# A change to a kernel

A Trainium2 kernel in Tile. Each change is traced through the code before it is run; then its result is given, and at the end why.

## The inputs

From the reference program:

~~~python
D_MODEL = 1024
BATCH = 1
SEQ = 512
DEPTH = 1
CHUNK = 64
D_MIX = D_MODEL
HEAD_DIM = 64
ATT_WIDTH = 3 * D_MIX // 8
ATT_HEADS = ATT_WIDTH // HEAD_DIM
ATT_PAST_CHUNKS = 8
ATT_BAND = (ATT_PAST_CHUNKS + 1) * CHUNK
REL_CLIP = 128
ML_WIDTH = 3 * D_MIX // 8
ML_HEADS = ML_WIDTH // HEAD_DIM
CONV_WIDTH = 4
GLA_WIDTH = D_MIX - ATT_WIDTH - ML_WIDTH
GLA_HEADS = 4
GLA_DV = GLA_WIDTH // GLA_HEADS
GLA_DK = GLA_DV // 2
GLA_KW = GLA_HEADS * GLA_DK
GLA_RANK = 16
GLA_TAU = 16.0
IN_SPLITS = (ATT_WIDTH, ATT_WIDTH, ATT_WIDTH, ATT_WIDTH,
             ML_WIDTH, ML_WIDTH, ML_WIDTH, ML_WIDTH, ML_HEADS, ML_HEADS, ML_WIDTH,
             GLA_KW, GLA_KW, GLA_WIDTH, GLA_RANK, GLA_WIDTH)
D_IN = sum(IN_SPLITS)
EPS = 1e-6
NEG = -1e30
MLA_HEADS = 8
QK_NOPE_DIM = 64
QK_ROPE_DIM = 32
QK_HEAD_DIM = QK_NOPE_DIM + QK_ROPE_DIM
V_HEAD_DIM = 64
Q_LORA_RANK = 256
KV_LORA_RANK = 128
ROPE_THETA = 10000.0
Q_BLOCK = 128
MLA_OUT = MLA_HEADS * V_HEAD_DIM
RWKV_HEADS = 8
def setup_inputs(seed=0):
    out = dict(first_inputs(seed))
    for name, value in second_inputs(seed + 1).items():
        if name != "x":
            out[name + "_2"] = value
    return out
def setup_inputs(seed=0):
    import zlib
    import numpy as np
    out = dict(_drawn_inputs(seed))
    spreads = {}
    factors = {'b_alpha': 2.772,
     'rel_bias': 7.004,
     'q_norm_g_2': 3.966,
     'kv_norm_g_2': 3.301,
     'mla_out_g_2': 4.472,
     'rwkv_w2_2': 8.0,
     'rwkv_a0_2': 4.002,
     'rwkv_a2_2': 4.034,
     'rwkv_k_k_2': 8.0,
     'rwkv_k_a_2': 5.991,
     'rwkv_gn_g_2': 6.605,
     'rwkv_gn_b_2': 7.302,
     'router_b_2': 3.964,
     'exp_b1_2': 8.0,
     'exp_b2_2': 6.427,
     'ln2_g_2': 2.809,
     'ln2_b_2': 2.863}
    for name, (base, spread) in spreads.items():
        noise = np.random.default_rng([zlib.crc32(name.encode()), seed]).standard_normal(out[name].shape)
        drawn = base * np.exp(spread * noise) if base else spread * noise
        out[name] = __import__('jax').numpy.asarray(drawn.astype(out[name].dtype))
    for name, factor in factors.items():
        out[name] = (out[name] * factor).astype(out[name].dtype)
    return out
~~~

## The kernel

This version passes the check below. Parts that the changes do not touch are left out, as marked.

~~~python
import numpy as np
from contextlib import ExitStack
from types import SimpleNamespace
import concourse.bass as bass
from concourse import mybir
F32 = mybir.dt.float32
F32R = mybir.dt.float32r
I32 = mybir.dt.int32
U32 = mybir.dt.uint32
U8 = mybir.dt.uint8
AF = mybir.ActivationFunctionType
OP = mybir.AluOpType
AX = mybir.AxisListType
PSUM = bass.MemoryType.PSUM
P = 128
S = 512
# ... lines 17 to 19 left out
KD = D // P
# ... lines 21 to 25 left out
TOPK = 4
# ... lines 27 to 29 left out
PLACES = [0] + [r for pair in zip(range(17, E), range(2, 17)) for r in pair]
# ... lines 31 to 51 left out
def constants():
# ... lines 53 to 56 left out
    pairs = lambda s: ((t // s % 2 == 0) & (u // s == t // s + 1)).astype(np.float32)
    half = lambda m, s, j: m.reshape(P, 64 // s, 2, s)[:, :, j].reshape(P, 64)
    gm = [half(pairs(s), s, 1) for s in LEVELS]
# ... lines 60 to 71 left out
    for n, sz in enumerate((16, 32)):
        xy[:, 2 * n + 1] = half(pairs(sz), sz, 1)
        xy[:, 2 * n] = half(pairs(sz).T, sz, 0)
# ... lines 75 to 84 left out
    c["bd2"] = np.kron(np.eye(2), np.ones((64, 64))).astype(np.float32)
# ... lines 86 to 91 left out
class K:
    def __init__(self, tc, nc, I, ctx):
        self.tc, self.nc, self.I, self.ctx = tc, nc, I, ctx
        self.uid = 0
    def pool(self, name, bufs=1, space=None, ctx=None, side=None):
# ... lines 97 to 102 left out
    def t(self, pool, shape, dt=F32, tag=None, bufs=None):
        self.uid += 1
        kw = {}
        if tag is not None:
            kw["tag"] = tag
        if bufs is not None:
            kw["bufs"] = bufs
        return pool.tile(list(shape), dt, name=f"{tag or 't'}_{self.uid}", **kw)
    def unit(self, src, nk, n, parts=None, after=(), gain=None):
        nc = self.nc
        assert nk * n <= self.usize
        raw = self.t(self.rawp, [P, self.usize], tag="raw")
# ... lines 115 to 121 left out
        hi, lo = parts
        with ExitStack() as order:
            for ins in after:
                order.enter_context(self.tc.issue_after(ins))
# ... lines 126 to 136 left out
    def stream(self, ctx, usize, raw, hi, lo, side="right"):
# ... lines 138 to 142 left out
def setup(k, ctx):
    nc, I = k.nc, k.I
# ... lines 145 to 156 left out
    k.ones = k.t(cp, [P, P], tag="ones")
    nc.vector.memset(k.ones, 1.0)
def transpose_split(k, psp, src, nk, hi, lo, scale=None, src_tag=None):
    nc = k.nc
    for kk in range(nk):
        ps = k.t(psp, [P, S], tag="ps")
# ... lines 163 to 165 left out
def evac_split(k, ps, hi, lo, sc=None):
# ... lines 167 to 171 left out
        nc.scalar.activation(hi, ps, AF.Identity, scale=sc)
        nc.vector.scalar_tensor_tensor(out=lo, in0=ps, scalar=sc, in1=hi.bitcast(F32), op0=OP.mult, op1=OP.subtract)
def block1(k):
    nc, I, tc = k.nc, k.I, k.tc
    st = ExitStack()
    with st:
# ... lines 178 to 186 left out
        with body:
            hp = k.pool("hn1", 1, None, body)
            hh = k.t(hp, [P, KD, S], F32R, tag="hh")
            hl = k.t(hp, [P, KD, S], F32R, tag="hl")
            with k.tc.tile_pool(name="x1", bufs=1) as xp:
# ... lines 192 to 198 left out
                for _ in range(WARM):
                    nc.tensor.matmul(warm[:, :P], k.ones, k.ones, start=True, stop=True)
# ... lines 201 to 209 left out
                transpose_split(k, psp, lambda t, kk: x[:, t, kk * P:(kk + 1) * P], KD, hh, hl,
# ... lines 211 to 215 left out
            def proj_T_pieces(c0, n, evac):
                nf = n // P
                us = [k.unit(w[:, i * 4:(i + 1) * 4, c0:c0 + n], 4, n) for i in range(2)]
                pss = [k.t(mmp, [P, S], tag="mm") for _ in range(nf)]
                for i, (uh, ul) in enumerate(us):
                    for f in range(nf):
                        for j in range(4):
                            kk = i * 4 + j
                            fs = slice(f * P, (f + 1) * P)
                            k.mm3(pss[f], uh[:, j, fs], ul[:, j, fs], hh[:, kk], hl[:, kk], kk == 0, kk == KD - 1)
# ... lines 226 to 237 left out
            def proj_tok_pieces(c0, n, evac):
# ... lines 239 to 242 left out
                pss = [k.t(mmp, [P, S], tag="mm") for _ in range(NT)]
                for i, (uh, ul) in enumerate(us):
                    for t in range(NT):
                        for j in range(kc):
                            kk = i * kc + j
                            ts = slice(t * P, (t + 1) * P)
                            k.mm3(pss[t][:, :n], hh[:, kk, ts], hl[:, kk, ts], uh[:, j], ul[:, j], kk == 0, kk == KD - 1)
# ... lines 250 to 257 left out
            with ExitStack() as c2:
                more = attention_inputs(k, a, proj_T_pieces, proj_tok_pieces, ap[0])
                gla(k, proj_T, proj_tok, psp, psb, y, c2, more)
                run_all(more)
# ... lines 262 to 306 left out
        pss = [k.t(mmp, [P, S], tag="mm") for _ in range(NT)]
# ... lines 308 to 318 left out
        pss = [k.t(mmp, [P, S], tag="mm") for _ in range(NT)]
# ... lines 320 to 330 left out
    k.nc.scalar.activation(th, ps, AF.Tanh, scale=0.5)
# ... lines 332 to 342 left out
def gla(k, proj_T, proj_tok, psp, psb, y, ctx, more):
    nc, I = k.nc, k.I
# ... lines 345 to 354 left out
        raw = k.t(mp, [P, nm], tag="raw")
# ... lines 356 to 435 left out
    together([levels()], more, FILL)
# ... lines 437 to 494 left out
                nc.vector.tensor_mul(sq, sq, h3(gain))
                nc.vector.scalar_tensor_tensor(out=h3(out[:, t]), in0=h3(G[:, t]), scalar=1.0, in1=sq, op0=OP.add, op1=OP.mult)
    return apply
def mlstm(k, proj_T, proj_tok, psp, psb, y, mp, mw, more, step, early):
    nc, I = k.nc, k.I
    gctx = ExitStack()
    tp = k.pool("mlt", 1, None, gctx)
    gate = k.t(mp, [P, NT, 38], tag="gate")
    nc.gpsimd.memset(gate, 0.0)
    A = y[:, :, 384:768]
    v = k.t(mp, [P, NT, 6, 65], tag="v")
    nc.gpsimd.memset(v, 1.0)
    gg = k.t(mp, [P, 384], tag="gg")
    nc.scalar.dma_start(gg, I["rv"][0:1, RV["ml_g"]].to_broadcast([P, 384]))
    nsel = k.t(mp, [38, 6, P], F32R, tag="nsel")
    nc.vector.scalar_tensor_tensor(
        out=nsel, in0=k.ident[0:38, 0:6].unsqueeze(2).to_broadcast([38, 6, P]), scalar=-1.0,
        in1=k.ident[0:38, 32:38].unsqueeze(2).to_broadcast([38, 6, P]), op0=OP.mult, op1=OP.subtract)
    def ev_o(t, ps):
        nc.scalar.copy(gate[:, t, 0:6], ps[:, 384:390])
        nc.scalar.copy(gate[:, t, 32:38], ps[:, 390:396])
        nc.scalar.activation(A[:, t], ps[:, :384], AF.Tanh, scale=0.5)
    proj_tok(2688, 396, ev_o)
    pg = k.t(psb, [P, S], tag="ps")
    for t in range(NT):
        nc.tensor.transpose(pg[:38, t * P:(t + 1) * P], gate[:, t], k.ident)
    lf = k.t(tp, [6, S], tag="lf")
    log_sigmoid(k, tp, lf, pg[32:38], S, slice(32, 38), k.pv[32:38, PV["bf"]])
    zero = k.t(mw, [P, S], tag="Dt")[0:6]
    nc.vector.memset(zero, 0.0)
    F = k.t(tp, [6, S], tag="F")
    nc.vector.tensor_tensor_scan(out=F, data0=lf, data1=zero, initial=0.0, op0=OP.add, op1=OP.add)
    um = k.t(tp, [38, S], tag="um")
    nc.gpsimd.memset(um, 0.0)
    M = k.t(tp, [P, S], tag="ls_a")[0:38]
    nc.gpsimd.memset(M, 0.0)
    nc.vector.scalar_tensor_tensor(out=um[0:6], in0=pg[0:6], scalar=k.pv[0:6, PV["bi"]], in1=F, op0=OP.add, op1=OP.subtract)
    nc.vector.tensor_tensor_scan(out=M[0:6], data0=um[0:6], data1=um[0:6], initial=0.0, op0=OP.max, op1=OP.max)
    nc.vector.tensor_add(um[32:38], F, M[0:6])
    Mr = k.t(mp, [38, S], F32R, tag="M")
    nc.vector.tensor_copy(Mr, M)
    nc.vector.tensor_sub(Mr[32:38], M[0:6], Mr[0:6])
    pu = k.t(psb, [P, S], tag="ps")
    for t in range(NT):
        nc.tensor.transpose(pu[:, t * 38:(t + 1) * 38], um[:, t * P:(t + 1) * P], k.ident[:38, :38])
    uT = k.t(mp, [P, NT, 38], tag="uT")
    nc.vector.tensor_copy(uT, pu[:, :NT * 38].rearrange("p (t n) -> p t n", t=NT))
    em = k.t(mp, [P, NT, 6], tag="em")
    nc.scalar.activation(em, uT[:, :, 32:38], AF.Exp, scale=-1.0)
    gctx.close()
    cw = k.t(mp, [P, 24], tag="cw")
    nc.vector.tensor_scalar_mul(cw, k.pv[:, PV["conv"]], 0.5)
    qk = k.t(mp, [P, 6, S], tag="qk")
    def conv(f0):
        def ev(f, ps):
            f = f0 + f
            c = k.t(mw, [P, S], tag="cv")
            th = k.t(mw, [P, S], tag="Dt")
            nc.scalar.activation(c, ps, AF.Identity, scale=cw[:, f * 4 + 3:f * 4 + 4])
            for j in (2, 1, 0):
                d = 3 - j
                nc.vector.scalar_tensor_tensor(out=c[:, d:], in0=ps[:, :S - d], scalar=cw[:, f * 4 + j:f * 4 + j + 1],
                                               in1=c[:, d:], op0=OP.mult, op1=OP.add)
            nc.scalar.activation(th, c, AF.Tanh)
            nc.vector.scalar_tensor_tensor(out=qk[:, f], in0=th, scalar=1.0, in1=c, op0=OP.add, op1=OP.mult)
        return ev
    for i in range(3):
        proj_T(1536 + 256 * i, 256, conv(2 * i))
    def ev_v(t, ps):
        nc.scalar.copy(v[:, t, :, 0:64], ps[:, :384].rearrange("p (h d) -> p h d", h=6))
    proj_tok(2304, 384, ev_v)
    num = k.t(mp, [P, NT, 6, 65], tag="num")
    pctx = ExitStack()
    pp = k.pool("mlp", 1, None, pctx)
    def pair(m):
        hh = (2 * m, 2 * m + 1)
        pm = []
        for h in hh:
            pm.append(k.t(psp, [P, S], tag="ps"))
            nc.tensor.matmul(pm[-1], nsel[:, h], Mr, start=True, stop=True)
# ... lines 575 to 581 stand in the diff
                                        base=0, channel_multiplier=-1)
            pss = [k.t(p_, [P, S], tag="ps") for p_ in (psp, psb)]
            for a, ps in enumerate(pss):
# ... lines 585 to 595 stand in the diff
                for j in range(i + 1):
                    nc.tensor.matmul(po[:, i * 65:(i + 1) * 65], sd[a][j][:, (i - j) * P:(i - j + 1) * P], v[:, j, h],
                                     start=j == 0, stop=j == i)
# ... lines 599 to 608 stand in the diff
    nc.vector.scalar_tensor_tensor(out=rden, in0=num[:, :, :, 64], scalar=-1.0, in1=num[:, :, :, 64], op0=OP.mult, op1=OP.max)
    nc.vector.tensor_max(rden, rden, em)
    nc.vector.reciprocal(rden, rden)
    nc.vector.tensor_scalar_mul(gg, gg, 0.25)
    norm = head_norm(k, mw, num[:, :, :, 0:64], rden.rearrange("p t h -> p (t h)"), A, A, 6, gg)
    early(3084, 384)
    norm()
    def ev_g(t, ps):
        B = k.t(mw, [P, S], tag="cv")[:, :384]
        silu2(k, mw, B, ps[:, :384], 384, "Dt")
        nc.vector.tensor_mul(A[:, t], A[:, t], B)
    proj_tok(3084, 384, ev_g)
def attention_inputs(k, a, proj_T_pieces, proj_tok_pieces, ap):
    nc, I = k.nc, k.I
    qk = a.qk = k.t(ap, [P, 6, S], tag="qk")
    v = a.v = k.t(ap, [P, NT, 384], tag="v")
    bias = a.bias = k.t(ap, [P, 6, S], tag="bias")
    nc.scalar.dma_start(bias, I["relx"])
    for h in range(6):
        nc.gpsimd.memset(bias[0:64, h, S - 64:], NEG)
    def ev(f0):
        def e(f, ps):
            if f0 + f < 3:
                nc.scalar.mul(qk[:, f0 + f], ps, 0.125)
            else:
                nc.scalar.copy(qk[:, f0 + f], ps)
        return e
    for i in range(3):
        yield from proj_T_pieces(256 * i, 256, ev(2 * i))
    def ev_v(t, ps):
        nc.scalar.copy(v[:, t], ps[:, :384])
    yield from proj_tok_pieces(768, 384, ev_v)
def attention(k, a, psp, y, aw, step):
    nc = k.nc
    qk, v, bias = a.qk, a.v, a.bias
    def scores(i, m):
        pss = [k.t(psp, [P, S], tag="ps") for _ in range(2)]
        for a, ps in enumerate(pss):
            hs = slice(a * 64, a * 64 + 64)
            nc.tensor.matmul(ps[:, :(i + 1) * P], qk[hs, m, i * P:(i + 1) * P], qk[hs, 3 + m, :(i + 1) * P], start=True, stop=True)
        return pss
    def head(i, h, st):
        if h == 0:
            st.sums = k.t(aw, [P, 6], tag="sums")
        def out():
            if h == 0:
                st.po = k.t(psp, [P, S], tag="ps")
            return st.po[:, h * 64:(h + 1) * 64]
        if h % 2 == 0:
            st.ps = scores(i, h // 2)
        yield from softmax_pv(k, aw, psp, None, None, bias[:, h], lambda j: v[:, j, h * 64:(h + 1) * 64], out,
                              st.sums[:, h:h + 1], i, 1.0, st.ps[h % 2])
        if h % 2:
            step()
        if h == 5:
            nc.vector.reciprocal(st.sums, st.sums)
            nc.vector.tensor_mul(y[:, i, 0:384].rearrange("p (h d) -> p h d", h=6),
                                 st.po[:, :384].rearrange("p (h d) -> p h d", h=6),
                                 st.sums.unsqueeze(2).to_broadcast([P, 6, 64]))
    for i in range(NT):
        st = SimpleNamespace()
        for h in range(6):
            run_all(head(i, h, st))
def attention_gate(k, proj_tok_pieces, y, aw):
    nc = k.nc
    def ev_g(t, ps):
        g = k.t(aw, [P, S], tag="s")[:, :384]
        silu2(k, aw, g, ps[:, :384], 384, "pT")
        o = y[:, t, 0:384]
        nc.vector.scalar_tensor_tensor(out=o, in0=o, scalar=0.5, in1=g, op0=OP.mult, op1=OP.mult)
    return proj_tok_pieces(1152, 384, ev_g)
def softmax_pv(k, pool, psp, qT, kT, bias, v, out, total, i, scale, ps=None):
    nc = k.nc
    L = (i + 1) * P
    if ps is None:
        ps = k.t(psp, [P, S], tag="ps")
        nc.tensor.matmul(ps[:, :L], qT, kT[:, :L], start=True, stop=True)
    s = k.t(pool, [P, S], tag="s")
    mx = k.t(pool, [P, 1], tag="mx")
    nc.vector.tensor_tensor_reduce(out=s[:, :L], in0=ps[:, :L], in1=bias[:, S - L:], scale=1.0, scalar=-3.0e38,
                                   op0=OP.add, op1=OP.max, accum_out=mx)
    nc.vector.tensor_scalar_mul(mx, mx, -scale)
    nc.scalar.activation(s[:, :L], s[:, :L], AF.Exp, bias=mx, scale=scale, accum_out=total)
    yield
    pt = k.t(psp, [P, S], tag="ps")
    for j in range(i + 1):
        nc.tensor.transpose(pt[:, j * P:(j + 1) * P], s[:, j * P:(j + 1) * P], k.ident)
    pT = k.t(pool, [P, S], tag="pT")
    nc.any.tensor_copy(pT[:, :L], pt[:, :L])
    yield
    out = out()
    for j in range(i + 1):
        nc.tensor.matmul(out, pT[:, j * P:(j + 1) * P], v(j), start=j == 0, stop=j == i)
def staggered(gens):
    cur = None
    for g in gens:
        next(g)
        yield
        if cur is not None:
            yield from cur
        cur = g
    yield from cur
def together(gens, fill=None, rate=0.0):
    gens = list(gens)
    due = 0.0
    while gens:
        n = len(gens)
        for g in list(gens):
            if next(g, gens) is gens:
                gens.remove(g)
            due += rate / n
            while due >= 1.0:
                next(fill, None)
                due -= 1.0
def run_all(gen):
    for _ in gen:
        pass
def summed(k, ps, group):
    for i, (o, a, b) in enumerate(group):
        k.nc.tensor.matmul(ps[:, o], a, b, start=i == 0, stop=i == len(group) - 1)
def bcast(k, pool, name, tag, n=None, off=0, bufs=None, eng=None):
    sl = RV[name]
    n = n or sl.stop - sl.start
    t = k.t(pool, [P, n], tag=tag, bufs=bufs)
    (eng or k.nc.scalar).dma_start(t, k.I["rv"][0:1, sl.start + off:sl.start + off + n].to_broadcast([P, n]))
    return t
I1, I2 = 2, 3
# ... lines 736 to 742 stand in the diff
MAGIC = 12582912.0
def rope_tables(k, psp):
    nc, I = k.nc, k.I
    k.cosn = k.t(k.cp, [P, NT, 16], tag="cosn")
    k.sinn = k.t(k.cp, [P, NT, 16], tag="sinn")
    k.cst = k.t(k.cp, [P, S], tag="cst")
    with ExitStack() as st:
        p = k.pool("rope", 1, None, st)
        pi = k.t(p, [P, NT], I32, tag="pi")
        nc.scalar.dma_start(pi, I["pos"])
        invf = k.t(p, [P, 16], tag="invf")
        nc.scalar.dma_start(invf, I["invf"])
        pf = k.t(p, [P, NT], tag="pf")
        nc.vector.tensor_copy(pf, pi)
        ang = k.t(p, [P, NT, 16], tag="ang")
        n = k.t(p, [P, NT, 16], tag="n")
        half = k.t(p, [P, 1], tag="half")
        nc.vector.memset(half, float(np.pi / 2))
        nc.vector.tensor_mul(ang, pf.unsqueeze(2).to_broadcast([P, NT, 16]), invf.unsqueeze(1).to_broadcast([P, NT, 16]))
        nc.vector.tensor_scalar(out=n, in0=ang, scalar1=float(1 / (2 * np.pi)), scalar2=MAGIC, op0=OP.mult, op1=OP.add)
        nc.vector.tensor_scalar_add(n, n, -MAGIC)
        for c in (C1, C2, C3):
            nc.vector.scalar_tensor_tensor(out=ang, in0=n, scalar=-c, in1=ang, op0=OP.mult, op1=OP.add)
        nc.vector.tensor_scalar(out=ang, in0=ang, scalar1=3.1415925, scalar2=-3.1415925, op0=OP.min, op1=OP.max)
        nc.scalar.activation(k.sinn, ang, AF.Sin)
        nc.vector.scalar_tensor_tensor(out=n, in0=ang, scalar=-1.0, in1=ang, op0=OP.mult, op1=OP.max)
        nc.scalar.activation(k.cosn, n, AF.Sin, scale=-1.0, bias=half)
        cs = k.t(p, [P, NT, 2, 16, 2], tag="cs")
        for j in range(2):
            nc.vector.tensor_copy(cs[:, :, 0, :, j], k.cosn)
            nc.vector.tensor_scalar_mul(cs[:, :, 1, :, j], k.sinn, 1.0 if j else -1.0)
        ps = k.t(psp, [P, S], tag="ps")
        for t in range(NT):
            nc.tensor.transpose(ps[:64, t * P:(t + 1) * P], cs[:, t].rearrange("p a b c -> p (a b c)"), k.ident)
        nc.vector.tensor_copy(k.cst[64:128], ps[:64])
class Mod:
    def __init__(self, k, pool, psp):
        self.k, self.pool, self.psp = k, pool, psp
        nc = k.nc
        c = k.pv[:, PV["c"]]
        self.act = k.t(pool, [P, 8], tag="cact", bufs=1)
        nc.scalar.activation(self.act, c, AF.Tanh, scale=0.5)
        nc.vector.scalar_tensor_tensor(out=self.act, in0=self.act, scalar=1.0, in1=c, op0=OP.add, op1=OP.mult)
        nc.vector.tensor_scalar_mul(self.act, self.act, 0.5)
        self.acc = None
        self.cols = k.t(pool, [P, 4, KD], tag="cols", bufs=1)
        self.todo = [(v, kk) for v in range(6) for kk in range(KD)]
        self.raw = []
        self.wait = 13
    def load(self):
        k = self.k
        n = 6 * KD - len(self.todo) + len(self.raw)
        if n == 6 * KD:
            return
        v, kk = divmod(n, KD)
        self.raw.append(k.t(self.pool, [P, D], tag="mraw"))
        k.nc.sync.dma_start(self.raw[-1], k.I["ada_w"][kk * P:(kk + 1) * P, v * D:(v + 1) * D])
    def step(self):
        self.wait -= 1
        if self.wait > 0:
            return
        if self.wait == 0:
            for _ in range(2):
                self.load()
        elif self.todo:
            self.piece(*self.todo.pop(0))
            self.load()
    def finish(self):
        while self.todo:
            self.step()
    def piece(self, v, kk):
        k = self.k
        nc = k.nc
        raw = self.raw.pop(0)
        if kk == 0:
            self.acc = k.t(self.pool, [P, D], tag="acc", bufs=1)
            nc.vector.tensor_scalar_mul(self.acc, raw, self.act[:, 0:1])
        else:
            nc.vector.scalar_tensor_tensor(out=self.acc, in0=raw, scalar=self.act[:, kk:kk + 1], in1=self.acc,
                                           op0=OP.mult, op1=OP.add)
        if kk < KD - 1:
            return
        ps = k.t(self.psp, [P, S], tag="ps")
        for j in range(KD):
            nc.tensor.matmul(ps[:, j:j + 1], self.acc[:, j * P:(j + 1) * P], k.ones[:, 0:1], start=True, stop=True)
# ... lines 828 to 846 left out
    raw = k.t(pool, [P, D], tag="mraw")
# ... lines 848 to 881 left out
class Block2:
    def __init__(self, k):
        self.k = k
        self.hctx = ExitStack()
        hp = k.pool("h2", 1, None, self.hctx, "right")
        self.hh = k.t(hp, [P, KD, S], F32R, tag="hh")
        self.hl = k.t(hp, [P, KD, S], F32R, tag="hl")
# ... lines 889 to 905 left out
    def inputs(self, t, x, pool, psp):
# ... lines 907 to 915 left out
        for i in range(2):
# ... lines 917 to 930 left out
            nc.scalar.copy(self.hh[:, ks, ts], h)
            nc.vector.tensor_sub(self.hl[:, ks, ts], h, self.hh[:, ks, ts])
    def run(self, stream, ctx, tail):
# ... lines 934 to 936 left out
        with ExitStack() as st:
            self.rwkv_setup(st)
            lat = self.lp = k.pool("mlat", 1, None, st)
            with ExitStack() as s0:
# ... lines 941 to 946 left out
                for f in range(4):
                    together([self.quarter(f), self.projections(f + 1) if f < 3 else self.mla_lat(lat)] + sub)
# ... lines 949 to 953 left out
            with ExitStack() as s1:
# ... lines 955 to 964 left out
                with ExitStack() as s2:
                    self.mp = k.pool("rwi", 4, None, s2)
                    together([self.invert(0), self.invert(1)] + sub, mla, RATES[0])
                    together([self.invert(2), self.invert(3)], mla, RATES[1])
                with ExitStack() as s2:
                    self.mp = k.pool("rwm", 4, None, s2)
                    together([self.chain(f) for f in range(4)], mla, RATES[2])
# ... lines 972 to 1000 left out
    def proj_T(self, *c0):
# ... lines 1002 to 1004 left out
        pss = [k.t(self.mmp, [P, S], tag="mm") for _ in c0]
        for s in (slice(0, S // 2), slice(S // 2, S)):
            for ps, (uh, ul) in zip(pss, us):
                for kk in range(KD):
                    k.mm3(ps[:, s], uh[:, kk], ul[:, kk], self.hh[:, kk, s], self.hl[:, kk, s], kk == 0, kk == KD - 1)
        return pss
    def projections(self, f, pk=None):
# ... lines 1012 to 1014 left out
        for n, (c, i) in enumerate(((512, 4), (0, 0), (1024, 8))):
            ps = pk
            if n or pk is None:
# ... lines 1018 to 1020 left out
                for kk in range(KD):
                    k.mm3(ps, uh[:, kk], ul[:, kk], self.hh[:, kk], self.hl[:, kk], kk == 0, kk == KD - 1)
# ... lines 1023 to 1029 left out
        nc, I = k.nc, k.I
# ... lines 1031 to 1058 left out
    def quarter(self, f):
        k = self.k
        q = self.q[f]
        yield from self.feature(f, q.km, q.rm)
        yield from self.removal(q)
    def mixed(self, f, ps, out):
        k = self.k
        k.nc.scalar.activation(out, ps, AF.Identity, scale=self.c["om"][:, f:f + 1])
# ... lines 1067 to 1093 left out
    def feature(self, f, km, rm):
# ... lines 1095 to 1125 left out
        for t in range(NT):
            nc.vector.tensor_tensor_scan(out=cs[:, t, 1:], data0=th[:, t * P:(t + 1) * P], data1=k.ones, initial=0.0,
# ... lines 1128 to 1166 left out
        ps = k.t(self.psp, [P, S], tag="ps")
# ... lines 1168 to 1170 left out
    def removal(self, q):
        k = self.k
        nc, c = k.nc, self.c
        pss = [k.t(self.psp, [P, S], tag="ps") for _ in range(2)]
# ... lines 1175 to 1179 left out
        for a, ps in enumerate(pss):
# ... lines 1181 to 1189 left out
    def substitute(self, qs):
# ... lines 1191 to 1202 left out
        for _ in range(3):
# ... lines 1204 to 1253 left out
        lo, hi = slice(0, 64), slice(64, 128)
# ... lines 1255 to 1260 left out
        py = ps_of()
# ... lines 1262 to 1265 left out
    def chain(self, f):
# ... lines 1267 to 1280 left out
        for t in range(NT):
            mo = k.t(mp, [P, 2, 3, P], tag="mo")
            pss = [ps_of() for _ in range(2)]
# ... lines 1284 to 1376 left out
    def mla_lat(self, lp):
        k = self.k
        nc, I = k.nc, k.I
# ... lines 1380 to 1382 left out
        for ch in range(2):
            cs = slice(ch * 208, (ch + 1) * 208)
            us = [k.unit(w[:, i * 4:(i + 1) * 4, cs], 4, 208) for i in range(2)]
            pss = [k.t(self.mmp, [P, S], tag="mm") for _ in range(2)]
            for i, (uh, ul) in enumerate(us):
                for t in range(NT):
                    o = pss[t // 2][:, (t % 2) * 208:(t % 2 + 1) * 208]
                    yield
                    for j in range(4):
                        kk = i * 4 + j
                        ts = slice(t * P, (t + 1) * P)
                        k.mm3(o, self.hh[:, kk, ts], self.hl[:, kk, ts], uh[:, j], ul[:, j],
# ... lines 1395 to 1409 left out
        nc, I = k.nc, k.I
# ... lines 1411 to 1431 left out
        ps = k.t(self.psp, [P, S], tag="ps")
# ... lines 1433 to 1445 left out
        nc, I = k.nc, k.I
# ... lines 1447 to 1450 left out
        ps = k.t(self.psp, [P, S], tag="ps")
# ... lines 1452 to 1464 left out
    def mla_attend(self):
# ... lines 1466 to 1470 left out
        def head(g, i, h, st):
# ... lines 1472 to 1476 left out
            hh = 2 * g + h
# ... lines 1478 to 1481 left out
            yield from softmax_pv(k, aw, self.psp, st.qT[:, h, i * P:(i + 1) * P], st.kT[:, h], self.tri,
                                  lambda j: self.v[:, j, hh * 64:(hh + 1) * 64], out, sums[:, h:h + 1], i,
# ... lines 1484 to 1498 left out
        sts = [SimpleNamespace(sums=[None] * NT) for _ in range(4)]
        yield from staggered([head(g, i, h, sts[g]) for g in range(4) for i in range(NT) for h in range(2)])
        yield from self.mla_out()
    def mla_out(self):
        k = self.k
        nc, ap = k.nc, self.ap
        hi = k.t(ap, [P, 3, S], F32R, tag="qh")
# ... lines 1506 to 1518 left out
        def units(k0, nh, parts):
            return [k.unit(wo[:, k0 + kk:k0 + kk + 1, nh * S:(nh + 1) * S], 1, S, pp and [a.unsqueeze(1) for a in pp],
                           gain=buf[:, nh:nh + 1] if k0 else None)
                    for kk, pp in enumerate(parts)]
# ... lines 1523 to 1542 left out
        hi = k.t(ap, [P, 3, S], F32R, tag="qh")
# ... lines 1544 to 1552 left out
class Tail:
# ... lines 1554 to 1586 left out
    def mix_out(self, b):
# ... lines 1588 to 1591 left out
        with ExitStack() as st:
# ... lines 1593 to 1615 left out
            rs = [SimpleNamespace() for _ in range(NT)]
            routes = []
            done = []
            for i in range(n + 4):
# ... lines 1620 to 1622 left out
                with tc.issue_after(done[-1][1]):
# ... lines 1624 to 1631 left out
            self.after = self.slots(pw, [0], self.first)
    def router(self, psp):
        k = self.k
        nc, I, p = k.nc, k.I, self.mp
        self.rw = k.t(p, [P, KD, E], tag="rws")
        ps = k.t(psp, [P, S], tag="ps")
        with ExitStack() as st:
# ... lines 1639 to 1641 left out
            for kk in range(KD):
                nc.tensor.matmul(ps[:, :E], k.ones, self.rw[:, kk], start=kk == 0, stop=kk == KD - 1)
# ... lines 1644 to 1666 left out
    def route(self, t, rt, pool):
# ... lines 1668 to 1686 left out
        pp = k.t(self.psp, [P, S], tag="ps")
        nc.tensor.matmul(pp[:, :E], k.ones, r.before[:, t], start=True, stop=False)
        nc.tensor.matmul(pp[:, :E], r.strict, r.mask[:, t], start=False, stop=True)
        nc.vector.scalar_tensor_tensor(out=r.pm[:, t], in0=pp[:, :E], scalar=1.0, in1=r.mask[:, t], op0=OP.add, op1=OP.mult)
# ... lines 1691 to 1696 left out
        nc.scalar.copy(r.pos[:, t], pp[:, :E])
# ... lines 1698 to 1727 left out
        r.before = k.t(pool, [P, NT, E], tag="before")
# ... lines 1729 to 1732 left out
        r.slot = k.t(pool, [P, 2], tag="slot")
# ... lines 1734 to 1751 left out
    def slots(self, pool, es, ps=None):
# ... lines 1753 to 1772 left out
        ps = k.t(self.psp, [P, S], tag="ps")
# ... lines 1774 to 1780 left out
    def places_of(self, pool):
# ... lines 1782 to 1787 left out
        nc.tensor.matmul(pc[:, W], k.ones, tot, start=True, stop=True)
# ... lines 1789 to 1792 left out
        more = k.t(pool, [E, E], tag="more")
        self.rank = k.t(pool, [E, 1], tag="rank")
        nc.vector.scalar_tensor_tensor(out=key, in0=self.cnt[W], scalar=float(E), in1=self.places[W, 2], op0=OP.mult, op1=OP.add)
        nc.vector.tensor_mul(more, key, k.ident[W, W])
        nc.vector.tensor_reduce(out=own, in_=more, axis=AX.X, op=OP.add)
        nc.vector.tensor_scalar(out=more, in0=key, scalar1=own, scalar2=None, op0=OP.is_gt)
        nc.vector.tensor_reduce(out=self.rank, in_=more, axis=AX.X, op=OP.add)
        self.takes = k.t(pool, [P, E], tag="takes")
        nc.gpsimd.memset(self.takes, 0.0)
        nc.vector.tensor_scalar(out=self.takes[W], in0=self.places[W, 0], scalar1=self.rank, scalar2=None, op0=OP.is_equal)
        po = k.t(self.psp, [P, S], tag="ps")
        nc.tensor.matmul(po[0:1, W], r.slot[W, 1:2], self.takes[W], start=True, stop=True)
        self.order = k.t(pool, [1, E], I32, tag="order")
        nc.vector.tensor_scalar_mul(self.order, po[0:1, W], -1.0)
        self.gT = k.t(pool, [E, S], tag="gT")
        mT = k.t(pool, [E, S], tag="mT")
        for src, dst in ((r.ge, self.gT), (r.pm, mT)):
            pg = k.t(self.psp, [P, S], tag="ps")
            for t in range(NT):
                nc.tensor.transpose(pg[W, t * P:(t + 1) * P], src[:, t], k.ident)
            nc.scalar.copy(dst, pg[W])
        pp = k.t(self.psp, [P, S], tag="ps")
        for i, src in enumerate((self.gT, mT)):
            for t in range(NT):
                c = (i * NT + t) * E
                nc.tensor.matmul(pp[:, c:c + E], src[:, t * P:(t + 1) * P], self.takes[W], start=True, stop=True)
        p4 = pp[:, :2 * NT * E].rearrange("p (i t e) -> p i t e", i=2, t=NT)
        nc.vector.tensor_scalar_mul(r.val[:, :, :, 2], p4[:, 0], 0.5)
        nc.vector.tensor_copy(r.pm, p4[:, 1])
    def rest(self, pool):
        k = self.k
        nc = k.nc
        W = slice(0, E)
        tmp = k.t(pool, [E, E], tag="more")
        held = k.t(pool, [E, 1], tag="own")
        nc.vector.tensor_mul(tmp, self.takes[W], self.places[W, 1])
        nc.vector.tensor_reduce(out=held, in_=tmp, axis=AX.X, op=OP.add)
        ps = k.t(self.psp, [P, S], tag="ps")
        nc.tensor.matmul(ps[:, W], held.to_broadcast([E, P]), k.ident[W, W], start=True, stop=True)
        self.held = k.t(pool, [P, E], tag="held")
        nc.vector.tensor_copy(self.held, ps[:, W])
        over = k.t(pool, [P, E + 1], tag="over")
        nc.vector.tensor_sub(over[:, W], self.cnt, self.held)
        nc.vector.tensor_scalar_max(over[:, W], over[:, W], 0.0)
        nc.vector.tensor_reduce(out=over[:, E:], in_=over[:, W], axis=AX.X, op=OP.max)
        self.over = k.t(pool, [P, E + 1], I32, tag="overi")
        nc.vector.tensor_copy(self.over, over)
    def make_lists(self, pool):
        k, r = self.k, self.r
        nc, tc = k.nc, k.tc
        pad = k.t(pool, [P, NT, E, 2], I32, tag="pad")
        nc.gpsimd.memset(pad, 0)
        nc.gpsimd.iota(pad[:, :, :, 0], [[0, NT * E]], base=S, channel_multiplier=1)
        nc.sync.dma_start(self.lists.rearrange("(b p e) two -> p b (e two)", p=P, e=E),
                          pad.rearrange("p b e two -> p b (e two)"))
        pairs = k.t(pool, [P, NT, TOPK, 2], I32, tag="pairs")
        nc.gpsimd.iota(pairs[:, :, :, 0], [[P, NT], [0, TOPK]], base=0, channel_multiplier=1)
        nc.vector.tensor_scalar_mul(pairs[:, :, :, 1].bitcast(F32), r.g, 0.5)
        pk = k.t(pool, [P, NT, TOPK], tag="pk")
        dest = k.t(pool, [P, NT, TOPK], I32, tag="dest")
        for t in range(NT):
            tmp = k.t(pool, [P, TOPK, E], tag="tmp")
            nc.vector.tensor_sub(r.pos[:, t], r.pos[:, t], self.held)
            nc.vector.tensor_mul(tmp, self.one_hot(t, pool), r.pos[:, t].unsqueeze(1).to_broadcast([P, TOPK, E]))
            nc.vector.tensor_reduce(out=pk[:, t], in_=tmp, axis=AX.X, op=OP.add)
        far = k.t(pool, [P, NT, TOPK], tag="far")
        nc.vector.tensor_scalar(out=far, in0=pk, scalar1=0.0, scalar2=2.0 ** 20, op0=OP.is_lt, op1=OP.mult)
        nc.vector.scalar_tensor_tensor(out=pk, in0=pk, scalar=float(E), in1=r.idf, op0=OP.mult, op1=OP.add)
        nc.vector.tensor_add(dest, pk, far)
        scat = []
        for t in range(NT):
            for j in range(TOPK):
                s = nc.gpsimd.indirect_dma_start(
                    out=self.lists, out_offset=bass.IndirectOffsetOnAxis(ap=dest[:, t, j:j + 1], axis=0),
                    in_=pairs[:, t, j], in_offset=None, bounds_check=S * E - 1, oob_is_err=False)
                for o in scat:
                    tc.declare_no_dep(s.ins, o.ins, reason="each place of the lists is written once")
                scat.append(s)
    def experts(self, ctx):
        k = self.k
        nc, I, tc = k.nc, k.I, k.tc
        self.prev = None
        self.mw = mw = k.pool("moew", 2, None, ctx, "right")
        xg = [k.t(mw, [P, D], tag="xg") for _ in range(2)]
        for x in xg:
            nc.vector.memset(x, 0.0)
# ... lines 1879 to 1884 stand in the diff
        self.gt2 = k.t(self.late, [P, 256], tag="gt2q")
        for n in range(4):
            v = MR["gt2"]
            nc.scalar.dma_start(self.gt2[n * 32:(n + 1) * 32], k.modr[v:v + 1, n * 256:(n + 1) * 256].to_broadcast([32, 256]))
        xg = self.gather(self.idx[:, 1:2])
        before = None
        for j in range(E):
            if j == 0:
                e, takes = 0, k.ident[:, 0:1]
            else:
                e = nc.values_load(self.order[0:1, j:j + 1], engines=[mybir.EngineType.SP], min_val=0, max_val=E - 1)
                takes = self.takes[:, j:j + 1]
            nxt = SimpleNamespace(nb=BLOCKS[j], rows=self.rows[:, j], gate=self.gate[:, j])
            one, nxt.two = self.weight(e)
            then = {}
            if j % 2 == 0 and j + 2 < E:
                then[0] = lambda: self.slots(mw, [j + 2, j + 3])
            if before is not None and before.uT is None:
                then[2] = lambda: self.turn_u(before)
            if j + 1 < E:
                def following():
                    nonlocal x, xg
                    x = self.turned(xg)
                    if j + 2 < E:
                        xg = self.gather(self.idx[:, j + 2:j + 3])
                if j:
                    then[4] = following
            self.up(nxt, x, takes, one, then)
            if before is not None:
                self.down(before)
            if j == 0:
                self.turn_u(nxt)
                self.down(nxt)
                following()
                nxt = None
            before = nxt
            with tc.issue_after(self.sc):
                if j in (2, 10):
                    self.last_rows(j // 8)
                if j == E - 1:
                    self.final_rows()
            if j in LB:
                with tc.issue_after(self.sc):
                    self.last_bias(*divmod(LB.index(j), NT))
        self.turn_u(before)
        self.down(before)
        self.rest(self.late)
        most = nc.values_load(self.over[0:1, E:E + 1], min_val=0, max_val=S)
        with tc.If(most > 0):
            self.make_lists(mw)
            with tc.For_i(0, E, 1) as e:
                n = nc.values_load(self.over[0:1, bass.ds(e, 1)], min_val=0, max_val=S)
                with tc.If(n > 0):
                    self.more(e, 0)
                    for blk in range(1, NT):
                        with tc.If(n > P * blk):
                            self.more(e, blk)
    def more(self, e, blk):
        k = self.k
        nc = k.nc
        self.prev = None
        slots = k.t(self.mw, [P, 2], I32, tag="slots")
        nc.sync.dma_start(slots, self.lists.rearrange("(b p e) two -> b p e two", p=P, e=E)[blk, :, bass.ds(e, 1)]
                          .rearrange("p a two -> p (a two)"))
        takes = k.t(self.mw, [P, 1], tag="pickb")
        nc.vector.tensor_copy(takes, k.ident[:, bass.ds(e, 1)])
        f = k.t(self.mw, [P, 1, 2], tag="f1")
        nc.vector.tensor_copy(f[:, :, 0], slots[:, 0:1])
        nc.vector.tensor_copy(f[:, :, 1], slots[:, 1:2].bitcast(F32))
        rows, gate = (k.t(self.mw, [P, 1, 4], dt, tag=n) for dt, n in ((I32, "rowsb"), (F32, "gateb")))
        self.spread_rows(f, 1, rows, gate)
        x = self.turned(self.gather(slots[:, 0:1]))
        one, two = self.weight(e)
        st = SimpleNamespace(nb=4, rows=rows[:, 0], gate=gate[:, 0], two=two)
        self.up(st, x, takes, one, {})
        self.turn_u(st)
        self.down(st)
    def gather(self, slots):
        k = self.k
        xg = k.t(self.mw, [P, D], tag="xg")
# ... lines 1965 to 1968 left out
    def turned(self, xg):
        k = self.k
        col = lambda a, kk: k.modc[:, a, kk:kk + 1]
        x = k.t(self.mw, [P, KD, P], tag="x")
# ... lines 1973 to 1984 left out
    def up(self, st, x, takes, units, then):
        k = self.k
        nc, tc = k.nc, k.tc
        mw = self.mw
        mm = nc.tensor.matmul
        ps = [k.t(self.hp, [P, S], tag="h") for _ in range(st.nb)]
        with ExitStack() as order:
            if self.prev is not None:
                order.enter_context(tc.issue_after(self.prev))
            for i in range(KD):
# ... lines 1995 to 2001 left out
                if i == KD - 2:
# ... lines 2003 to 2005 left out
                    bias = k.t(mw, [P, S], tag="bias")
# ... lines 2007 to 2010 left out
    def swiglu(self, ps, bias):
        k = self.k
        nc = k.nc
        mw = self.mw
        h = k.t(mw, [P, S], tag="h")
        nc.vector.tensor_add(h, ps, bias)
        pv = h.rearrange("p (n two) -> p n two", two=2)
        g = k.t(mw, [P, 256], tag="sg")
        l = k.t(mw, [P, 256], tag="sl")
        th = k.t(mw, [P, 256], tag="sth")
        u = k.t(mw, [P, 256], tag="u", bufs=4)
# ... lines 2022 to 2027 left out
    def turn_u(self, st):
        k = self.k
        st.uT = []
        for b0 in range(0, st.nb, 2):
# ... lines 2032 to 2035 left out
            uT = k.t(self.mw, [P, 4, P], tag="uT")
            st.uT += [uT[:, 0:2], uT[:, 2:4]][:n]
            k.nc.scalar.copy(uT[:, :2 * n], ps[:, :2 * n * P].rearrange("p (a n) -> p a n", a=2 * n))
    def down(self, st):
# ... lines 2040 to 2042 left out
        ps = [k.t(self.yp, [P, S], tag="y") for _ in range((st.nb + 1) // 2)]
        of = lambda b: ps[b // 2][:, b % 2 * 256:(b % 2 + 1) * 256]
        with tc.issue_after(self.prev):
# ... lines 2046 to 2056 left out
        for b in range(st.nb):
            y = k.t(self.mw, [P, 256], tag="y", bufs=4)
# ... lines 2059 to 2065 left out
    def last_rows(self, n):
        k = self.k
        ns = slice(n * S, (n + 1) * S)
        rows = k.t(self.mw, [P, 4, S], tag="rows", bufs=1)
# ... lines 2070 to 2074 left out
    def last_bias(self, n, t):
# ... lines 2076 to 2081 left out
        ps = k.t(self.psp, [P, S], tag="ps")
        nc.tensor.matmul(ps, self.gT[:, t * P:(t + 1) * P], b2, start=True, stop=True)
        z = k.t(self.mw, [P, S], tag="lbz", bufs=1)
        nc.vector.tensor_mul(z, ps, gt)
        nc.gpsimd.tensor_add(x, x, z)
    def final_rows(self):
        k = self.k
        rows = k.t(self.mw, [P, 2, D], tag="rows", bufs=1)
# ... lines 2090 to 2092 left out
    def final(self, out):
# ... lines 2094 to 2100 left out
        tiny = k.t(self.mw, [P, NT, 4], tag="tiny", bufs=1)
# ... lines 2102 to 2117 left out
def tail(k, t, out):
    with ExitStack() as ctx:
        t.hp = k.pool("mmh", 4, PSUM, ctx)
# ... lines 2121 to 2190 left out
def kernel(**inputs):
    import concourse.bacc as bacc
    import concourse.tile as tile
    from concourse.bass_utils import run_bass_kernel_spmd
    nc = bacc.Bacc("TRN2", target_bir_lowering=False, num_devices=1)
    arrays = {"in_" + n: a for n, a in host(inputs).items()}
    I = {n[3:]: nc.dram_tensor(n, a.shape, mybir.dt.from_np(a.dtype), kind="ExternalInput").ap() for n, a in arrays.items()}
# ... lines 2198 to 2202 left out
~~~

## The check

Each version is built for the chip and then run in the instruction-level simulator with its race detector on. The run must end, and the outputs must be finite and agree with the reference within bounds. A version can fail by a data race, a semaphore race, a deadlock, NaN or inf, wrong values, a read of memory that it has not written, or a refusal by the build. The simulator fills memory that was never written with NaN and refuses most reads of bytes that still belong to an earlier tile. Tile gives a tile its slot at its first write; tiles of one tag take their slots in the order in which the code first writes them, while other ready work may be reordered; a deadlock over slots is found when the kernel is built.

## Change 1, to the kernel above

~~~diff
--- before.py
+++ after.py
@@ -575,7 +575,7 @@
         sd = [[], []]
         for j in range(NT):
             n = S - j * P
-            Dt = [k.t(pp, [P, S], tag="Dp", bufs=2) for _ in hh]
+            Dt = [k.t(mw, [P, S], tag=tag) for tag in ("Dt", "cv")]
             for a, h in enumerate(hh):
                 nc.scalar.activation(Dt[a][:, :n], pm[a][:, j * P:], AF.Exp, bias=uT[:, j, h:h + 1])
                 nc.gpsimd.affine_select(out=Dt[a][:, :P], in_=Dt[a][:, :P], pattern=[[1, P]], compare_op=OP.is_ge, fill=0.0,
@@ -585,11 +585,10 @@
                 hs = slice(a * 64, a * 64 + 64)
                 nc.tensor.matmul(ps[:, :n], qk[hs, 3 + m, j * P:(j + 1) * P], qk[hs, m, j * P:], start=True, stop=True)
             for a, ps in enumerate(pss):
-                s = k.t(pp, [P, n], tag=f"sd{j}", bufs=3)
+                s = k.t(pp, [P, n], tag=f"sd{j}", bufs=4)
                 nc.vector.scalar_tensor_tensor(out=s[:, :n], in0=ps[:, :n], scalar=0.125, in1=Dt[a][:, :n], op0=OP.mult, op1=OP.mult)
                 sd[a].append(s)
-            if j % 2:
-                yield
+        yield
         for a, h in enumerate(hh):
             po = k.t(psp, [P, S], tag="ps")
             for i in range(NT):
@@ -599,10 +598,7 @@
             nc.scalar.copy(num[:, :, h], po[:, :NT * 65].rearrange("p (t d) -> p t d", t=NT))
             step()
             yield
-    def pairs():
-        for m in range(3):
-            yield from pair(m)
-    together([pairs()], more, MORE)
+    together([staggered([pair(m) for m in range(3)])], more, MORE)
     pctx.close()
     run_all(more)
     rden = k.t(mp, [P, NT, 6], tag="rden")
@@ -736,7 +732,7 @@
 LB = (4, 5, 6, 7, 12, 13, 14, 15)
 FILL = 1.0
 WARM = 56
-MORE = 1.0
+MORE = 1.8
 RATES = (1.8, 1.8, 2.7)
 C1, C2 = 6.28125, float(np.float32(2 * np.pi - 6.28125))
 C3 = float(2 * np.pi - 6.28125 - np.float64(np.float32(2 * np.pi - 6.28125)))
@@ -1879,6 +1875,10 @@
         xg = self.gather(self.idx[:, 0:1])
         self.pre += [self.load(self.weight(0)[1](i)) for i in range(EARLY - KD, 4)]
         self.biases(ctx)
+        idle = k.t(self.hp, [P, S], tag="h")
+        with tc.issue_after(self.after):
+            for _ in range(WARM // 2):
+                nc.tensor.matmul(idle[:, :P], k.ones, k.ones, start=True, stop=True)
         x = self.turned(xg)
         self.places_of(self.late)
         self.slots(mw, [1])
~~~

### Trace

1. The diff, hunk by hunk.
 - `Dt` leaves pool `pp` (tag `Dp`, 2 bufs) for pool `mw`, one tile under `Dt` and one under `cv`, [128,512] F32 each.
 - `sd0`..`sd3` in `pp` go from 3 to 4 bufs. The `yield` inside the j loop becomes one `yield` after it.
 - `pairs()` is removed. `staggered([pair(0), pair(1), pair(2)])` goes to `together`.
 - `MORE` goes from 1.0 to 1.8.
 - `experts` gains `idle`, a PSUM tile of `self.hp` tag `h`, and 28 matmuls under `tc.issue_after(self.after)`.

2. `Dt` tiles. For j=0, n=512: head a=0 takes tag `Dt`, head a=1 takes tag `cv`. The write is `activation(Dt[a][:, :n], ...)`, then `affine_select` rewrites columns 0..127, then the `scalar_tensor_tensor` reads `Dt[a][:, :n]`. Every column read was written: n=512, 384, 256, 128 for j=0..3, and the select touches only 128 columns, which even j=3 has written. Does one slot per tag suffice, since the buffer count of `mw` is not printed? Two heads use two different tags, so both are live with one slot each. At j=1 the first write of the new `Dt` waits for the j=0 `scalar_tensor_tensor`. That instruction needs the `Dt` tile, a score tile and an `sd0` slot, none of which comes after j=1. The wait is met.

3. Other users of those two tags. `zero` is a slice of a `Dt` tile and its last reader is the scan into `F`, earlier in the code. In `conv`, `c` (`cv`) and `th` (`Dt`) last appear in the product into `qk[:, f]`, before `pair` starts. After `together`, `ev_g` and `silu2` take `cv` and `Dt` again, and `head_norm` receives `mw`; all are written in code after the last pair. The fill `more` is `attention_gate`, whose printed evacuation takes `s` and `pT` tiles of pool `aw` and writes `y`, not `mw`. No tile of these tags is held across a `yield` in `pair`, because the only readers of `Dt` are inside the j loop. This closes.

4. The order under `staggered`.
 - First trip: `next(pair 0)` runs its whole j loop, then a yield; `cur` is None, so `cur` becomes pair 0.
 - Middle trip: `next(pair 1)` runs its j loop, a yield, then `yield from cur` emits pair 0's two output heads (2 yields).
 - Last: `next(pair 2)`, a yield, pair 1's heads, then the final `yield from cur` gives pair 2's heads.
 Each generator is run to its end, so all six heads write `num[:, :, h]`. Are locals mixed between pairs? `hh`, `pm`, `sd` and `Dt` are locals of each generator, so pair 0 keeps its own `sd` while pair 1 runs. The shared names `qk`, `v`, `uT`, `Mr`, `nsel` are only read there.

5. Slots of `sd{j}`. Pair 0 takes slots 1 and 2 of each tag, pair 1 slots 3 and 4. With 3 bufs pair 1's second head would have waited on pair 0's output matmuls, emitted later; 4 bufs avoid that. Pair 2's first `sd0` write needs a slot of pair 0. Its readers are the `po` matmuls `sd[a][j][:, (i - j) * P:(i - j + 1) * P]`, written before `next(pair 2)`. At i=3, j=0 the slice is 384:512 of a 512-wide tile; at i=3, j=3 it is 0:128 of a 128-wide tile. Bounds hold.

6. PSUM slots of tag `ps` in `psp`. Within a j step the live ones are `pm` (2) and one `pss`; the other `pss` is from `psb`. `pm` is last read by the j=3 activations, before the yield, so no `ps` tile stays open across it. The tag order is: pair 0 pm and scores, pair 1 pm and scores, pair 0 `po`, `po`, pair 2 pm, and so on. Could a cycle join this ring and the `sd` ring? Pair 1's scores need `sd` slots 3 and 4, which are free. Pair 0's `po` then needs a slot that pair 1's `pm` or scores release, and these depend on no `po`. Pair 2's scores wait for pair 0's `po` matmuls, which come earlier in both rings. No cycle.

7. `po` accumulation. For each i the group over j runs start to stop before i+1 starts in the same bank. The Trainium skill (PSUM page) says the first matmul's flag clears bits over the bank but not data, so completed columns 0..64 keep their sums while columns 65..129 start. `step()` follows the evacuation copy of `po`; a `Mod.piece` may take `ps` tiles there, while no `pm` of another pair has readers still to be emitted. Six step calls remain.

8. The rate. `staggered` yields 3 + 6 = 9 times. 9 × 1.8 is 16.2, plus one advance of `due` when the generator ends; the old version had 4 × 3 = 12 yields at 1.0. `next(fill, None)` tolerates an exhausted `more`, and `run_all(more)` finishes what remains. Do pieces hold `mm` tiles that pairs need? Pairs take from `psp`, `psb`, `pp` and `mw`; the pieces take `mm` from `mmp` plus the weight units, and their evacuations take `s` and `pT` tiles of `aw`. `early` and the next `proj_tok` come only after `run_all(more)`. The projections before `together` see the same state of `more` as before.

9. Space in `pp`. Per partition, `sd0`..`sd3` are 2048+1536+1024+512 = 5120 bytes. Old: 3×5120 + 2×2048 = 19456. New: 4×5120 = 20480. Growth is 1024 bytes, and `mw` gains nothing because both tags already exist there at [P,S]. The full total cannot be formed from the printed lines.

10. The `idle` tile. `t.hp` is `k.pool("mmh", 4, PSUM, ctx)`, opened in `tail`. Output [128,128] F32 is 512 bytes in one bank, and both operands are `k.ones`, [P,P] F32 in SBUF, filled by `memset(k.ones, 1.0)` in `setup`. Shapes and memories are legal, the same form as the `warm` matmuls. Nothing reads `idle`, so no value depends on it, and each matmul has start=True. Does it block `up`? `up` takes `st.nb` tiles of tag `h`; one that lands on the idle slot waits for its release, that is for 28 matmuls with no dependence on `up`. No PSUM bank is read by another engine at that time for this tile.

11. `tc.issue_after(self.after)`. The attribute is set in `mix_out` by `self.after = self.slots(pw, [0], self.first)`, and `tc` is bound in `experts`. The return of `slots` is in lines left out, so its type is not shown. If it is an instruction, an edge exists only from PE instructions when it is a PE one, and it points to an instruction already traced, so these edges alone make no cycle. The neighbours on PE are that earlier `slots` work and the transposes of `turned`, which need no `h` tile of `idle`.

12. Weighing. Slots, bounds, accumulation and ordering close. The riskiest new access is pair 2 rewriting `sd` slots while pair 0's output matmuls read them; `yield from cur` in `staggered`, placed before the next `next(g)`, together with `bufs=4`, closes it. What remains open is the 1024 bytes against an unseen total and the unseen return of `slots`. Neither gives a printed fault, so a pass is the forecast.

Verdict before the run: it passes the check (chance of passing: 85 in 100).

### Result

The version passed the check. It also gave the right result on a Trainium2 chip.

## Why change 1 passed

A near version deadlocked:

~~~text
DeadlockException: Deadlock detected!
Tile ps_498_2450 (needed by I-2451, InstMatmult from kernel.py::574) is waiting for a slot of tag 'ps' of pool 'ps1' (bufs=3); all of that tag's slots are held by ps_467_2382, ps_468_2384, ps_497_2448.
Tile Dt_511_2486 (needed by I-2488, InstActivation from kernel.py::580) is waiting for a slot of tag 'Dt' of pool 'mlw' (bufs=2); all of that tag's slots are held by Dt_499_2452, Dt_505_2466.
Tile ps_508_2473 (needed by I-2475, InstMatmult from kernel.py::586) is waiting for a slot of tag 'ps' of pool 'psb1' (bufs=1); all of that tag's slots are held by ps_502_2459.
[cut]
~~~

From that version to this one:

~~~diff
--- before.py
+++ after.py
@@ -589,6 +589,5 @@
                 nc.vector.scalar_tensor_tensor(out=s[:, :n], in0=ps[:, :n], scalar=0.125, in1=Dt[a][:, :n], op0=OP.mult, op1=OP.mult)
                 sd[a].append(s)
-            if j % 2:
-                yield
+        yield
         for a, h in enumerate(hh):
             po = k.t(psp, [P, S], tag="ps")
@@ -734,5 +733,5 @@
 FILL = 1.0
 WARM = 56
-MORE = 1.3
+MORE = 1.8
 RATES = (1.8, 1.8, 2.7)
 C1, C2 = 6.28125, float(np.float32(2 * np.pi - 6.28125))
~~~

The fragile place is `pm`, two `ps` tiles read by the activations of every j. With one score tile from `psp` they fill the three slots of tag `ps` (bufs=3 in the near version's message). The single `yield` after the j loop keeps this right: when `staggered` starts the next pair, the previous pair's `pm` has no reader still to be emitted.

The near version had `if j % 2:` before `yield`, so pair 0 stopped after j=1. `next(g)` then emitted pair 1's `pm`. `ps_498_2450`, needed by the `pm` matmul I-2451, waits while `ps_467_2382` and `ps_468_2384` (likely pair 0's `pm`) and `ps_497_2448` (likely pair 1's first) hold all slots. Pair 0's remaining activations come later. By numbering `Dt_511_2486` is likely pair 0's j=2 tile, waiting on `Dt_499_2452` and `Dt_505_2466` of pair 1. The reader of `Dt_499_2452` needs a `psp` score tile first written after `ps_498_2450`, so the cycle closes; the `psb1` wait is likely a consequence.

The rule is first-write slot order within a tag, from the check's description; the slot counts come from the message.

The trace in hindsight. The forecast was right. Step 6 decided it: "`pm` is last read by the j=3 activations, before the yield". The counts 9, 12, 5120, 19456, 20480 and 1024 recount correctly.

Step 12 names the `sd` slots as the riskiest access; Tile keeps a slot until its readers are done, so the risk there is a wait that cannot be met, and four buffers with the order of `staggered` close it; the near version broke on `pm`, which step 6 had already covered.

Step 11 rested on the left-out return of `slots`, step 9 on a total that cannot be formed, and step 2 on an unprinted buffer count. The pass settles that the build accepts the first and that space suffices; the near version's message gives `mlw` two `Dt` slots.

To carry over. When generators are interleaved over shared Tile pools, list at each `yield` the tiles that still have readers to emit, and add the most tiles of the same tag that the next generator holds at once before those readers. The sum must fit the tag's slots where those readers themselves wait behind the next generator's first writes, as they did in the near version.
